# A change to a kernel

A Trainium2 kernel in raw Bass. Each change is traced through the code before it is run; then its result is given, and at the end why.

## The inputs

From the reference program:

~~~python
D_MODEL = 1024
BATCH = 1
SEQ = 256
DEPTH = 1
CTX_LEN = 256
GRID_W = 64
D_MIX = 1024
HEAD_DIM = 64
N_Q_HEADS = 8
N_KV_HEADS = 2
Q_PER_KV = N_Q_HEADS // N_KV_HEADS
D_ATTN = N_Q_HEADS * HEAD_DIM
D_KV = N_KV_HEADS * HEAD_DIM
N_GM_GROUPS = 8
GM_GROUP_DIM = 64
D_GM = N_GM_GROUPS * GM_GROUP_DIM
CHUNK = 128
Q_BLOCK = 128
D_IN = D_ATTN + 2 * D_KV + 2 * D_GM
ROPE_THETA = 10000.0
N_EXPERTS = 16
CAPACITY_FACTOR = 2
EXPERT_FF = 2048
EPS = 1e-6
FF_HALF = 2816
F_GROUPS = 4
F_GROUP_DIM = 128
F_WIDTH = F_GROUPS * F_GROUP_DIM
M_HEADS = 4
M_HEAD_DIM = 256
M_WIDTH = M_HEADS * M_HEAD_DIM
CONV_K = 3
N_ADA = 9
COL_F = 0
COL_Q = COL_F + F_WIDTH
COL_K = COL_Q + M_WIDTH
COL_V = COL_K + M_WIDTH
COL_O = COL_V + M_WIDTH
COL_GATES = COL_O + M_WIDTH
COL_BR = COL_GATES + 4 * M_HEADS
IN_WIDTH = COL_BR + 2 * D_MODEL
DEPTH_3 = 2
N_META = 16
N_MIXERS = 2
RMS_EPS = 1e-6
MLA_HEADS = 8
QK_NOPE = 128
QK_ROPE = 64
V_HEAD = 128
Q_LORA = 384
KV_LORA = 256
ROPE_BASE = 10000.0
def setup_inputs(seed=0):
    out = dict(first_inputs(seed))
    for name, value in second_inputs(seed + 1).items():
        if name != "x":
            out[name + "_2"] = value
    for name, value in third_inputs(seed + 2).items():
        if name != "x":
            out[name + "_3"] = value
    return out
def setup_inputs(seed=0):
    import zlib
    import numpy as np
    out = dict(_drawn_inputs(seed))
    spreads = {}
    factors = {'q_gain': 8.0,
     'k_gain': 8.0,
     'v_gain': 3.889,
     'b_s': 4.027,
     'conv_b_2': 8.0,
     'a_norm_g_3': 8.0,
     'a_q_norm_g_3': 8.0,
     'a_kv_norm_g_3': 8.0,
     'b_norm_g_3': 41.22,
     'b_conv_b_3': 55.306,
     'b_b_rg_3': 64.0,
     'b_b_ig_3': 64.0,
     'final_norm_g_3': 169.095}
    for name, (base, spread) in spreads.items():
        noise = np.random.default_rng([zlib.crc32(name.encode()), seed]).standard_normal(out[name].shape)
        drawn = base * np.exp(spread * noise) if base else spread * noise
        out[name] = __import__('jax').numpy.asarray(drawn.astype(out[name].dtype))
    for name, factor in factors.items():
        out[name] = (out[name] * factor).astype(out[name].dtype)
    return out
~~~

## The kernel

This version passes the check below. Parts that the changes do not touch are left out, as marked.

~~~python
from contextlib import ExitStack
import numpy as np
import concourse.bass as bass
from concourse import mybir
F32 = mybir.dt.float32
F32R = mybir.dt.float32r
ALU = mybir.AluOpType
ACT = mybir.ActivationFunctionType
AX = mybir.AxisListType.X
D = 1024
NSLOT = 8
BIG = 12626
# ... lines 13 to 48 left out
    def at(self, *name):
        if not self.final:
            return self.names.get(name, (self.sem["v"], 1))
        return self.names[name]
# ... lines 53 to 60 left out
class Ring:
    def __init__(self, sems):
        self.sem = sems
        self.slot, self.value, self.before = {}, {}, {}
# ... lines 65 to 72 left out
        before, self.owner[i] = self.owner[i], name
        self.count[i] += 16 * loads
        self.slot[name], self.value[name], self.before[name] = i, self.count[i], before
# ... lines 76 to 80 left out
    def landed(self, name):
        return self.sem[self.slot.get(name, 0)], self.value.get(name, 16)
def steps(g, n):
    for _ in range(n):
        if next(g, None):
            break
# ... lines 87 to 89 left out
def both(a, b, n=1):
# ... lines 91 to 100 left out
def _build(nc, I, out, ctx):
# ... lines 102 to 112 left out
    big = sb("big", [128, BIG])
    cols = sb("cols", [128, NCOL])
    K = sb("K", [128, NCONST])
    cs_flat = sb("cs", [128, 64])
    mraw = sb("mraw", [128, 512])
    mcol1 = sb("mcol1", [128, 48, 2])
    mcol2 = sb("mcol2", [128, 72, 2])
    AB = sb("AB", [128, 64])
    AB2 = sb("AB2", [128, 72])
    BO = sb("BO", [128, 36])
    st = sb("st", [128, 64])
    tmpT = sb("tmpT", [128, 2, 512])
    tmp_row = tmpT[:, :, :].rearrange("p a b -> p (a b)")
    PB = [ctx.enter_context(nc.psum_tensor(f"pb{i}", [128, 512], F32)) for i in range(8)]
    T = Tally({"v": sem("vector_done"), "a": sem("scalar_done"), "g": sem("pool_done"), "t": sem("tensor_done")})
    R = Ring([sem(f"slot{i}_landed") for i in range(NSLOT)])
    at, last, landed = T.at, T.last, R.landed
    once = {n: sem(n + "_landed") for n in ("consts", "cols", "x", "ctx", "ctx_2", "ctx_2_again", "b_v", "meta", "mask3")}
    stored = sem("out_stored")
    cs = cs_flat[:, 0:32].rearrange("p (i k c) -> p i k c", i=2, k=8)
    def V(*names):
        return T.done("v", *names)
    def A(*names):
        return T.done("a", *names)
    def P(*names):
        return T.done("t", *names)
    def G(*names):
        return T.done("g", *names)
# ... lines 141 to 143 left out
    ident, ones = k("ident"), k("ones")
    def col(name, i=0, n=1):
        return cols[:, CO[name] + i:CO[name] + i + n]
# ... lines 147 to 161 left out
    def slot(name, n=2048, pat=None, parts=128, **dims):
        ap = ring[0:parts, R.slot.get(name, 0), 0:n]
        return ap.rearrange(pat, **dims) if pat else ap
    def load(sp, name, src, n, pat=None, hold=False, parts=128, **dims):
        i, before = R.place(name, hold, 1)
        if before is not None:
            sp.wait_ge(*at("free", before))
        sp.dma_start(slot(name, n, pat, parts, **dims), src).then_inc(R.sem[i], 16)
# ... lines 170 to 175 left out
    def XT(kk, c, n=128):
# ... lines 177 to 239 left out
        i, before = R.place(("s", c), False, 2)
# ... lines 241 to 280 left out
    def act_root(act, name, s, waits=(), scale=1.0):
# ... lines 282 to 299 left out
    def pe_turning(pe, name, tiles, regions, xn, waits=(), ends=(), b0=0):
        for w in waits:
            pe.wait_ge(*at(*w))
        for kk in range(8):
# ... lines 304 to 318 left out
        for kk, _ in enumerate(pe_turning(pe, *args, **kw)):
# ... lines 320 to 331 left out
        for kk in range(8):
# ... lines 333 to 344 left out
    def act_turn(act, name, regions, waits=()):
# ... lines 346 to 348 left out
        for kk in range(8):
# ... lines 350 to 359 left out
    def pe_rows(pe, name, tiles, nk, s0, b0, operand, col0, ready, waits=lambda i, j: (), between=None, order=None):
# ... lines 361 to 399 left out
        dve.tensor_tensor(rb(n, w)[1], x, rb(n, w)[0].bitcast(F32), ALU.subtract).then_inc(*V(("lowR", name, n)))
# ... lines 401 to 446 left out
    def pool_post(pool, name, nt, tmp, x0=0, waits=()):
# ... lines 448 to 486 left out
    def dve_squares2(dve, name, junk, s0=16):
# ... lines 488 to 501 left out
        for kk in range(6):
# ... lines 503 to 510 left out
        for kk in (6, 7):
# ... lines 512 to 515 left out
    def act_turn2(act, name, a, s, c0=0):
        for kk in range(8):
            if kk < 6:
                act.wait_ge(*at("turned", name, kk))
            act.activation(halves2(name, kk, c0)[0], vT[:, kk % 4, :], ACT.Copy).then_inc(*A(("highT", name, kk)))
            if kk in (3, 4):
                act.wait_ge(*at("turn", name, 3))
                act.wait_ge(*at("XT", name, kk - 1))
                if s is None:
                    act.activation(vT[:, (kk + 3) % 4, :], turn2_bank(kk + 3), ACT.Copy, scale=a(kk + 3)).then_inc(*A(("turned", name, kk + 3)))
                else:
                    act.activation(vT[:, (kk + 3) % 4, :], turn2_bank(kk + 3), ACT.Identity, bias=s(kk + 3), scale=a(kk + 3)).then_inc(
# ... lines 528 to 531 left out
        for kk in range(6):
# ... lines 533 to 550 left out
    def dve_post2(dve, name, row, banks, tmp, waits, ends):
        def product(i, j):
# ... lines 553 to 557 left out
            dve.tensor_tensor(tmp[2 * i + j], PB[banks[2 * i + j]][:, :], row[:, 512 * j:512 * j + 512], ALU.mult).then_inc(
                *V(("product", name, i, j), *(ends if i and j else [])))
        def add(i, j):
            x = X[:, i, 512 * j:512 * j + 512]
            dve.scalar_tensor_tensor(x, tmp[2 * i + j], st[:, i:i + 1], x, ALU.mult, ALU.add).then_inc(*V(("added", name, i, j)))
        for w in waits:
# ... lines 564 to 571 left out
        add(0, 1)
        dve_rstd(dve, (name, 1), st[:, 1:2])
        dve.wait_ge(*last("v"))
# ... lines 575 to 582 stand in the diff
        return PB[6 if v == TWO else 7]
    def gemv_raw(v):
        return tmpT[:, 0, :] if v == TWO else mraw[:, :]
    def sp_gemv(sp, group):
        for v in group:
# ... lines 588 to 594 stand in the diff
    def pe_gemv(pe, group, waits):
        def pick(v):
            pe.wait_ge(*at("mraw", v))
            raw, rows_ = gemv_raw(v), ident.rearrange("p (j c) -> p j c", j=4)[:, :, 0:2]
            for i in range(4):
                if v == TWO:
# ... lines 601 to 608 left out
        for v in group:
# ... lines 610 to 612 left out
            for w in waits.get(v, ()):
                pe.wait_ge(*at(*w))
            which, n = int(v[0] == "ada"), gemv_units(v)
            for u in range(n):
                s = slot((v, u))
                pe.wait_ge(*landed((v, u)))
# ... lines 619 to 622 left out
                e.then_inc(*P(("free", (v, u))))
# ... lines 624 to 627 left out
    def act_gemv(act, group, before=None):
        for v in group:
            n = gemv_units(v)
            for u in range(n):
                if u + 1 == n and v != TWO:
                    act.wait_ge(*at("free", (v, n - 1)))
                    if before:
                        act.wait_ge(*at("pick", before))
                    act.activation(gemv_raw(v), gemv_bank(v)[:, :], ACT.Copy).then_inc(*A(("mraw", v)))
                    before = v
                yield u + 1 == n
            if v == TWO:
                act.wait_ge(*at("free", (v, n - 1)))
                act.activation(gemv_raw(v), gemv_bank(v)[:, :], ACT.Copy).then_inc(*A(("mraw", v)))
    def dve_gemv(dve, group):
        def add(v):
            c, q = 16 * v[1], 2 if v == TWO else 4
            dve.wait_ge(*at("pick", v))
            dve.tensor_tensor((mcol1 if v[0] == "mod" else mcol2)[:, c:c + 4 * q, :].rearrange("p (j i) c -> p i j c", i=4),
                              gemv_bank(v)[:, 0:32].rearrange("p (i j c) -> p i j c", i=4, c=2)[:, :, 0:q, :],
                              col("b_mod" if v[0] == "mod" else "b_ada_2", c, 4 * q).rearrange("p (j i) -> p i j", i=4)[
                                  :, :, :, None].to_broadcast([128, 4, q, 2]), ALU.add).then_inc(*V(("mcol", v)))
        owed = []
        for v in group:
            if owed and v != TWO:
                add(owed.pop())
            for u in range(gemv_units(v)):
                yield u + 1 == gemv_units(v)
# ... lines 656 to 661 stand in the diff
    xn_1 = take(4, D)
    TL4 = [(X[:, i, :], 128, i, 128 * i) for i in range(4)]
    REG_1 = [(0, 256, lambda q: AB[:, q:q + 1], lambda q: mcol1[:, q, 0:1]),
# ... lines 665 to 673 left out
    gt1 = big[:, 7296:8320]
# ... lines 675 to 683 left out
    wrA = big[:, 8320:8448].rearrange("p (a n) -> p a n", a=8)
    shift_row = big[:, 12544:12560]
# ... lines 686 to 695 left out
    def sp_first(sp):
# ... lines 697 to 704 left out
        g2 = sp_gemv(sp, MOD[1:] + ADA)
        for q in range(8):
# ... lines 707 to 709 left out
                sp.dma_start(X[:, 2:4, :], I["ctx_2"].rearrange("a (t p) d -> p (a t) d", p=128)).then_inc(once["ctx_2"], 16)
            if q == 4:
# ... lines 712 to 718 stand in the diff
        for h in range(8):
            steps(g2, 2)
        R.let_go("ws")
        R.let_go("gains")
        load(sp, "router", I["w_router"][0].rearrange("(a p) n -> p a n", p=128), 128, "p (a n) -> p a n", a=8)
# ... lines 724 to 727 left out
    def turned1(e, kk, zs=(0, 1)):
        for z in zs:
            e.wait_ge(*at("turned", "h1", kk, z))
    def pe_first(pe):
        pe.wait_ge(*at("cs"))
# ... lines 733 to 751 left out
        g2 = pe_gemv(pe, MOD[1:] + ADA, {MOD[1]: [("turned", "h1", 7, 1)], ADA[0]: [("qkv_out", 0)]})
        for q in range(4):
            h, l = chunk(q)
            for part in (0, 1):
                for a in range(2):
# ... lines 757 to 759 left out
                    for i in ((0, 1), (0, 3, 1, 2))[part]:
                        if part == 0:
                            mm3(pe, PB[i][:, :], XT(kk, 128 * i), (h[:, a, 0:512], l[:, a, 0:512]), kk == 0, kk == 7)
                            continue
                        if kk == 0 and i:
                            turned1(pe, 1 if i == 3 else 3, ((1,), (1,), (0,))[i % 3])
# ... lines 766 to 772 stand in the diff
        def turned(i):
            if i < 2:
                pe.wait_ge(*at("qT", 0) if i else at("kv_out", 2))
                pe.wait_ge(*at("qp", i))
                for c in range(4):
                    e = pe.transpose(PB[4][:, 128 * c:128 * c + 128], qp[:, 128 * c:128 * c + 128], ident)
# ... lines 779 to 781 left out
            pe.transpose(PB[3][:, 0:128], kp if i < 2 else nrm[:, 512:640], ident).then_inc(*P(("kp_turned", i)))
        left = {(0, 1): ("qkv_out", 0), (1, 0): ("qkv_out", 1), (1, 1): ("kv_out", 0)}
        for q in range(4):
            h, l = chunk(4 + q)
            for a in range(2):
# ... lines 787 to 790 left out
                for i in range(2):
                    for j in range(2):
                        if kk == 0 and (i, j) in left:
                            pe.wait_ge(*at(*left[i, j]))
# ... lines 795 to 801 stand in the diff
        for n in range(16):
            i, r = n // 2 % 2, 64 * (n % 2)
            if n >= 4:
                pe.wait_ge(*at("mx1", n - 4))
            elif n != 1:
# ... lines 807 to 811 left out
        def gt_row(z):
# ... lines 813 to 815 left out
            pe.matmul(PB[5 + z][:, :], ones, gt_diag, start=True, stop=True).then_inc(*P(("row", "gt", z)))
# ... lines 817 to 871 left out
        def gating():
            for i in range(2):
# ... lines 874 to 882 left out
                e.then_inc(*P(("mixed", i), *([("free", "ws")] if i else [])))
# ... lines 884 to 899 left out
        pe.wait_ge(*landed("router"))
        pe.wait_ge(*at("mcol", MOD[2]))
        for kk in range(8):
            e = pe.matmul(PB[5][:, 0:16], mcol1[:, 24 + kk, 0:1].to_broadcast([128, 128]), router()[:, kk, :], start=kk == 0, stop=kk == 7)
        e.then_inc(*P(("shift_row",)))
# ... lines 905 to 908 left out
    def act_first(act):
# ... lines 910 to 912 left out
        for i, (l, c) in enumerate((("c", "c_ctx"), ("c_2", "c_ctx_2"))):
            act.activation(cs[:, i, :, 0], col(l, 0, 8), ACT.Silu).then_inc(*A())
            act.activation(cs[:, i, :, 1], col(c, 0, 8), ACT.Silu).then_inc(*A(*([("cs",)] if i else [])))
        act.wait_ge(*at("ones"))
# ... lines 917 to 923 left out
        for kk in range(8):
# ... lines 925 to 929 left out
            act.activation(v[:, 256:512], PB[TB[p][1]][:, 256 * a:256 * a + 256], ACT.Identity, bias=REG_1[1][3](kk),
                           scale=REG_1[1][2](kk)).then_inc(*A(("turned", "h1", kk, 1)))
            act.wait_ge(*last("a"))
            act.wait_ge(*at("turned", "h1", kk, 0))
            act.activation(HH[:, kk, :], v, ACT.Copy).then_inc(*A(("highT", "h1", kk)))
            if kk in (1, 3):
                sp_.upto(kk // 2)
        g2 = act_gemv(act, MOD[1:] + ADA, MOD[0])
# ... lines 938 to 944 stand in the diff
        def turned(i):
            if i < 2:
                act.wait_ge(*at("qp_turned", i))
                act.activation(qT1[:, :, 128 * i:128 * i + 128], PB[4][:, :].rearrange("p (c t) -> p c t", c=4), ACT.Copy,
                               scale=-0.125).then_inc(*A(("qT", i)))
            act.wait_ge(*at("kp_turned", i))
            act.activation(kT1[:, 128 * i:128 * i + 128], PB[3][:, 0:128], ACT.Copy).then_inc(*A(("kT", i)))
# ... lines 952 to 958 stand in the diff
        turned(3)
        act.wait_ge(*at("gm"))
# ... lines 961 to 964 left out
        for z in range(2):
            act.wait_ge(*at("row", "gt", z))
            act.activation(gt1[:, 512 * z:512 * z + 512], PB[5 + z][:, :], ACT.Copy).then_inc(*A(("rowed", "gt", z)))
        for j in (0, 2):
            q = MBC[j]
            act.wait_ge(*at("mb", q))
            act.activation(mbc[:, 2 * q:2 * q + 2, :], PB[4 + j % 2][:, :].rearrange("p (h t) -> p h t", h=2), ACT.Copy).then_inc(*A(("mbc", q)))
        def weights(t):
            for z in range(2):
                x = pT1[t % 2][:, 2 * z:2 * z + 2, :]
                act.wait_ge(*at("sub1", t, z))
                act.activation(x, x, ACT.Exp, scale=-1.0).then_inc(*A(("p1", t, z)))
        def o_high(g):
            act.wait_ge(*at("o_turned", g))
            act.activation(HH[:, g:g + 3:2, 0:256], PB[6][:, :].rearrange("p (c t) -> p c t", c=2), ACT.Copy).then_inc(*A(("o1_high", g)))
        def gating():
            for i in range(2):
                act.wait_ge(*last("a"))
                act.activation(tmp_row[:, 0:512], gm[:, i, 512:1024], ACT.Square, scale=512 ** -0.5, accum_out=st[:, 40 + i:41 + i]).then_inc(*A(("squares", "vv", i)))
            act_root(act, "vv", st[:, 40:42])
            for i in range(2):
# ... lines 986 to 988 left out
                act.activation(HH[:, 4:8, 128 * i:128 * i + 128], PB[6][:, :].rearrange("p (c t) -> p c t", c=4), ACT.Copy).then_inc(*A(("gated_high", i)))
# ... lines 990 to 1003 left out
    def dve_first(dve):
# ... lines 1005 to 1009 left out
        dve.memset(st[:], 1.0).then_inc(*V(("ones",)))
# ... lines 1011 to 1015 left out
        for i in range(2):
            dve.scalar_tensor_tensor(AB[:, 8 * i:8 * i + 8], mcol1[:, 8:16, i], 1.0, col("g_mix", 0, 8), ALU.add, ALU.mult).then_inc(
# ... lines 1018 to 1031 left out
            if p < 2:
                sp_.upto(p)
        g2 = dve_gemv(dve, MOD[1:] + ADA)
# ... lines 1035 to 1041 stand in the diff
        cos, sin = ([k("rope1")[:, 64 * i + 32 * z:64 * i + 32 * z + 32] for i in range(2)] for z in range(2))
        junk = pT1[0].rearrange("p a b -> p (a b)")
        gains = slot("gains", 1152)
        def norms():
            for i in range(4):
# ... lines 1047 to 1059 left out
                dve.tensor_tensor(dst.rearrange("p (h d) -> p h d", d=64), src.rearrange("p (h d) -> p h d", d=64),
                                  ss[:, :, None].to_broadcast([128, nh, 64]), ALU.mult).then_inc(*V())
                dve.wait_ge(*landed("gains"))
# ... lines 1063 to 1071 left out
                for c, (f1, f2, op) in enumerate(((cc, si, ALU.subtract), (si, cc, ALU.add))):
# ... lines 1073 to 1079 left out
                    dve.tensor_tensor(kp.rearrange("p (h c d) -> p c h d", c=2, d=32)[:, c], t1_1[:, 8:10], t2_1[:, 8:10], op).then_inc(
                        *V(*([("kp", i)] if c else [])))
                yield
# ... lines 1083 to 1089 stand in the diff
        steps(row, 1)
        for n in range(16):
            h = n // 4 + 4 * (n % 2)
# ... lines 1093 to 1107 left out
        def weights(t):
            for z in range(2):
# ... lines 1110 to 1116 left out
                dve.tensor_tensor(pT1[t % 2][:, 2 * z:2 * z + 2, :], half_bank(t, z)[:, :].rearrange("p (s t) -> p s t", s=2),
                                  mbc[:, head(t), None, :].to_broadcast([128, 2, 256]), ALU.subtract).then_inc(*V(("sub1", t, z)))
        def divided(g):
            dve.wait_ge(*at("pv1", 4 * g + 3))
            for i in range(2):
# ... lines 1122 to 1125 left out
                dve.tensor_tensor(o_1[i].rearrange("p (f q d) -> p q f d", f=2, d=64)[:, 2 * g:2 * g + 2], o[:, :, :, 0:64],
                                  rs[:, :, :, None].to_broadcast([128, 2, 2, 64]), ALU.mult).then_inc(*V(*([("o_1", g)] if i else [])))
# ... lines 1128 to 1131 left out
        def gating():
            dve_rstd(dve, "vv", st[:, 40:42])
            dve.wait_ge(*last("v"))
            for i in range(2):
# ... lines 1136 to 1140 left out
                dve.tensor_tensor(vv.rearrange("p (g d) -> p g d", g=8), PB[6][:, :].rearrange("p (g d) -> p g d", g=8),
                                  col("b_s", 0, 8)[:, :, None].to_broadcast([128, 8, 64]), ALU.add).then_inc(*V())
# ... lines 1143 to 1165 left out
        dve.tensor_tensor(wrA, router(), AB[:, 16:24, None].to_broadcast([128, 8, 16]), ALU.mult).then_inc(*V(("wrA",), ("free", "router")))
# ... lines 1167 to 1201 left out
    aff = take(2, 16)
    slotT = take(2, 16)
    hTf = act_[:, 0:2048].rearrange("p (a b) -> p a b", a=8)
# ... lines 1205 to 1279 left out
        for kk in range(8):
# ... lines 1281 to 1382 left out
    def dve_ctx(dve, sp_):
# ... lines 1384 to 1390 left out
                dve.tensor_tensor(hid_c, sl_c, PB[2][:, :], ALU.mult).then_inc(*V(("glu", "fc", p)))
# ... lines 1392 to 1455 left out
        for u in range(2, 10):
# ... lines 1457 to 1462 left out
            if u % 2 == 0:
                dve.wait_ge(*at("keys_c", h))
                for f in range(2):
# ... lines 1466 to 1470 left out
                    dve.tensor_scalar(o, pad_c[:, 0:256], col("conv_w_2", ci), col("conv_b_2", ci), ALU.mult, ALU.add).then_inc(*V())
                    for j in (1, 2):
                        dve.wait_ge(*last("v"))
                        dve.scalar_tensor_tensor(o, pad_c[:, j:j + 256], col("conv_w_2", 16 * j + ci), o, ALU.mult, ALU.add).then_inc(
                            *V(*([("k_c", h)] if f and j == 2 else [])))
            else:
# ... lines 1477 to 1479 left out
                dve.tensor_tensor(vac[h][:, :, 0:256], PB[2][:, :].rearrange("p (i n) -> p i n", i=2),
                                  bvc[:, None, 256 * h:256 * h + 256].to_broadcast([128, 2, 256]), ALU.add).then_inc(*V(("v_out_c", h)))
# ... lines 1482 to 1489 left out
    def sp_experts(sp, g2):
# ... lines 1491 to 1516 left out
        load(sp, "gf", I["rows"][:, RO["g_final"]:RO["g_final"] + 1024], 1024)
    def moe_bank(x, i, j):
        return 2 * i + j if x == 15 else 3
    def pe_experts(pe, g2):
        def x_turned(i):
            pe.wait_ge(*at("x1", i))
            pe.wait_ge(*at("wrA"))
            for b in range(2):
                for r in range(4):
                    kk = 4 * b + r
                    e = pe.transpose(PB[(4, 0)[i] + b][:, 128 * r:128 * r + 128], X[:, i, 128 * kk:128 * kk + 128], ident)
                e.then_inc(*P(("x_turned", i, b)))
        def route(i):
            for kk in range(8):
                if kk % 4 == 0:
                    pe.wait_ge(*at("xT", i, kk // 4))
                e = pe.matmul(PB[(6, 2)[i]][:, 0:16], hTf[:, kk, 128 * i:128 * i + 128], wrA[:, kk, :], start=kk == 0, stop=kk == 7)
            e.then_inc(*P(("routed", i)))
        steps(g2, 1)
        x_turned(0)
        steps(g2, 1)
        x_turned(1)
# ... lines 1539 to 1541 left out
        pe.wait_ge(*at("aff"))
        for i in range(2):
            e = pe.transpose(PB[4][0:16, 128 * i:128 * i + 128], aff[:, i, :], ident)
# ... lines 1545 to 1547 left out
        for i in range(2):
            e = pe.transpose(PB[4][:, 16 * i:16 * i + 16], rW[:, 128 * i:128 * i + 128], ident[0:16, 0:16])
# ... lines 1550 to 1558 left out
        for kk in range(8):
# ... lines 1560 to 1568 left out
        def scatter_weights(i):
            for q in range(4):
# ... lines 1571 to 1574 left out
                e.then_inc(*P(("gg_turned", i, q), *([("free", "gs")] if i and q == 3 else [])))
# ... lines 1576 to 1582 left out
        turn = pe_turning(pe, "ctx", TLC, REG_C, xn_c, waits=[("xe", 1, 6), ("xe", 1, 7)], b0=4)
        for x in range(16):
            for half, name in ((0, "w1"), (1, "w3")):
                if x:
                    pe.wait_ge(*at("ye", x - 1, half))
                for kk in range(8):
                    steps(ctx_units, len(units(x, 8 * half + kk)))
                    s = slot((name, x, kk))
                    pe.wait_ge(*landed((name, x, kk)))
# ... lines 1592 to 1596 left out
                    e.then_inc(*P(("free", (name, x, kk)), *([("up", x, half)] if kk == 7 else [])))
# ... lines 1598 to 1628 left out
    def act_experts(act, sp_, g2):
        ctx_units = act_ctx(act, sp_)
        act_ready(act)
        for i in range(2):
            act.wait_ge(*at("x1", i))
            act.wait_ge(*last("a"))
            act.activation(junk_1, X[:, i, :], ACT.Square, scale=1.0 / 32, accum_out=st[:, 16 + i:17 + i]).then_inc(*A(("squares", "h2", i)))
            for b in range(2) if i == 0 else ():
                act.wait_ge(*at("x_turned", 0, b))
                act.activation(hTf[:, 4 * b:4 * b + 4, 0:128], PB[4 + b][:, :].rearrange("p (k t) -> p k t", k=4), ACT.Copy).then_inc(
# ... lines 1639 to 1643 left out
        act.activation(aff, aff, ACT.Exp).then_inc(*A(("exp_aff",)))
# ... lines 1645 to 1647 left out
        act.activation(xh, xn_2, ACT.Copy).then_inc(*A(("xh",)))
        run(g2)
        def gathered(z, kk):
            o, c0, c1 = ((PB[2 + kk // 4][:, 128 * (kk % 4):128 * (kk % 4) + 128], 0, 128), (PB[4 + kk % 2][:, 0:384], 128, 512))[z]
            act.activation(xeT[:, kk, c0:c1], o, ACT.Identity, bias=mcol1[:, 24 + kk, 0:1], scale=AB[:, 16 + kk:17 + kk]).then_inc(
                *A(("xe", z, kk)))
        act.wait_ge(*at("gathered", 0, 0))
        for kk in range(4):
            gathered(0, kk)
        def scatter_weights(i):
            for q in range(4):
                act.wait_ge(*at("gg_turned", i, q))
                act.activation(gT[:, 4 * q:4 * q + 4, 128 * i:128 * i + 128], PB[2 + q % 2][:, :].rearrange("p (r t) -> p r t", r=4),
                               ACT.Copy).then_inc(*A(("gT", i, q)))
        for x in range(16):
# ... lines 1663 to 1668 left out
            act.activation(sil, PB[0][:, :], ACT.Silu).then_inc(*A(("silu", x)))
# ... lines 1670 to 1685 left out
                run(act_row(act, "gr_c", gr_c, 4))
        act_roots2(act, "xf", [big[:, 4096:5120], big[:, 4096:4608]], lambda i, j: [("moe", 15, i, j)], ready=True, s0=24)
    def ng(i):
# ... lines 1689 to 1700 stand in the diff
            dve.wait_ge(*at("x_turned", 1, b))
            dve.tensor_copy(hTf[:, 4 * b:4 * b + 4, 128:256], PB[b][:, :].rearrange("p (k t) -> p k t", k=4)).then_inc(*V(("xT", 1, b)))
        dve_rstd(dve, "h2", st[:, 16:18])
        mx = st[:, 8:10]
        for i in range(2):
            dve.wait_ge(*at("routed", i))
            dve.wait_ge(*at("rstd", "h2"))
            dve.scalar_tensor_tensor(aff[:, i, :], PB[(6, 2)[i]][:, 0:16], st[:, 16 + i:17 + i], shift_row, ALU.mult, ALU.add).then_inc(*V())
        dve.wait_ge(*last("v"))
        dve.tensor_reduce(mx, aff, AX, ALU.max).then_inc(*V())
        dve.wait_ge(*last("v"))
        dve.tensor_tensor(aff, aff, mx[:, :, None].to_broadcast([128, 2, 16]), ALU.subtract).then_inc(*V(("logits",)))
        dve_scaled(dve, "h2", TL2, lambda i: xn_2[:, i, :])
        dve.wait_ge(*at("exp_aff"))
        dve.tensor_reduce(mx, aff, AX, ALU.add).then_inc(*V())
# ... lines 1716 to 1718 left out
        dve.tensor_tensor(aff, aff, mx[:, :, None].to_broadcast([128, 2, 16]), ALU.mult).then_inc(*V(("aff",)))
# ... lines 1720 to 1738 left out
        for z, e0, e1 in ((0, 0, 4), (1, 4, 16)):
            for i in range(2):
                dve.tensor_tensor(posr[:, i, 32 * e0:32 * e1].rearrange("p (e s) -> p e s", s=32), slotT[:, i, e0:e1, None].to_broadcast(
                    [128, e1 - e0, 32]), k("slot")[:, None, :].to_broadcast([128, e1 - e0, 32]), ALU.is_equal).then_inc(*V(*([("pos", z)] if i else [])))
# ... lines 1743 to 1746 left out
        for kk in range(4, 8):
            gathered(0, kk)
        def scatter_weights(i):
            dve.wait_ge(*at("pos", 1))
            dve.wait_ge(*(at("gg_turned", 0, 3) if i else free_before("gs")))
            for c in range(4):
                dve.tensor_tensor(gg_view()[:, :, c, :], pos[:, i, :].rearrange("p (e s) -> p e s", e=16),
                                  aff[:, i, :, None].to_broadcast([128, 16, 32]), ALU.mult).then_inc(*V(*([("gg", i)] if c == 3 else [])))
# ... lines 1755 to 1779 left out
            dve.tensor_tensor(sil, sil, PB[1][:, :], ALU.mult).then_inc(*V(("glu", x)))
# ... lines 1781 to 1811 left out
    def act_meta(act, name):
# ... lines 1813 to 1820 left out
        act.activation(xm, X[0:16, 2, :], ACT.Square, scale=1.0 / 32, accum_out=s).then_inc(*A())
# ... lines 1822 to 1824 left out
        act.activation(xm, X[0:16, 2, :], ACT.Copy, scale=s).then_inc(*A(("xn", name, 2)))
    def pe_meta(pe, name, b):
        pe.wait_ge(*at("xn", name, 2))
        for kk in range(8):
# ... lines 1829 to 1834 left out
    def act_high_meta(act, name):
        act.wait_ge(*at("turned", name, "meta"))
        act.activation(HH[:, :, 0:16], vm, ACT.Copy).then_inc(*A(("highT", name, "meta")))
    def pool_low_meta(pool, name):
        pool.wait_ge(*at("highT", name, "meta"))
        pool.tensor_tensor(HL[:, :, 0:16], vm, HH[:, :, 0:16].bitcast(F32), ALU.subtract).then_inc(*G(("XT", name, "meta")))
# ... lines 1841 to 1853 left out
    class Half:
        def __init__(self, name, nt, nn, pre, sh, gates, s0, x_from):
# ... lines 1856 to 1860 left out
            self.tmp = [take(512), take(512)]
            self.products = [flat[:, 2048 + 512 * i:2560 + 512 * i] for i in range(4)]
            self.sl = [tmp_row[:, 0:256], self.tmp[1][:, 0:256]]
            self.up = [tmp_row[:, 256:512], self.tmp[1][:, 256:512]]
            self.tiles = [(X[:, i, :], 128, 16 + i, 128 * i) for i in range(nn)]
            self.regions = [(256 * z, 256 * z + 256, (lambda q, p=p: AB2[:, 8 * p + q:8 * p + q + 1]),
                             (lambda q, z=z: mcol2[:, sh * 8 + q, z:z + 1])) for z, p in enumerate(pre[:nn // 2])]
            self.rows = [(name, "row", z) for z in range(len(gates))]
        def row(self, z):
            return slot("gr_" + self.name)[:, D * z:D * z + D]
    fa = Half("fa", 2, 2, (0,), 0, (AB2[:, 40:48],), s_ffa, lambda i, j: [("xf", i, j)] + ([] if i else [("added", "fc", 1, 1)]))
    fb = Half("fb", 2, 2, (4,), 6, (AB2[:, 64:72],), s_ffb, lambda i, j: [("added", "wo2", i, j)])
    def sp_half(sp, F):
# ... lines 1874 to 1879 stand in the diff
        R.let_go("gr_" + F.name)
    def pe_half(pe, F):
        name, T_ = F.name, F.T
        pe_turn2(pe, name, F.xn)
        def rows():
            for z in range(len(F.gates)):
                yield from pe_row(pe, F.rows[z], F.tmp[0], 3, [])
        gen = rows()
        for p in range(11):
            for q in range(2):
                c = F.s0 + 2 * p + q
# ... lines 1891 to 1901 left out
                for f in range(2):
                    b = 4 * (p % 2) + 2 * q + f
                    if p >= 2:
                        pe.wait_ge(*at("summed", name, p - 2, q, f))
# ... lines 1906 to 1911 stand in the diff
                        e = both_columns(pe, PB[b], h[:, kk, 128 * f:128 * f + 128], l[:, kk, 128 * f:128 * f + 128], kk)
                    e.then_inc(*P(("ffn", name, p, q, f), *([("used", c)] if f else [])))
            if p <= 2 * len(F.gates):
# ... lines 1915 to 1925 stand in the diff
        act_turn2(act, name, *F.regions[0][2:])
        def rows():
# ... lines 1928 to 1930 left out
        for p in range(11):
            if p == 10:
                for n in range(2):
                    act_operand(act, name, n, F.hid[:, n, :], T_, [("glu", name, 0, n)])
            for q in range(2):
                sp_.upto(F.s0 + 2 * p + q + 1)
                if q == 0:
# ... lines 1938 to 1948 stand in the diff
            if n % 2 == 0:
# ... lines 1950 to 1955 stand in the diff
        dve_norm2(dve, name, F.xn)
        dve_turn2(dve, name, *F.regions[0][2:])
        def rows():
            for z in range(len(F.gates)):
                yield from dve_row(dve, F.rows[z], F.gates[z], F.tmp[0], [("row", F.rows[z - 1], 1)] if z else [])
        gen = rows()
        for p in range(11):
# ... lines 1963 to 1965 left out
            for q in range(2):
                sp_.upto(F.s0 + 2 * p + q + 1)
                for f in range(2):
                    if p and not q:
                        dve.wait_ge(*at("glu", name, p - 1, f))
# ... lines 1971 to 1976 stand in the diff
                    dve.tensor_tensor(F.hid[:, 2 * p + f, :], F.sl[f], F.up[f], ALU.mult).then_inc(*V(("glu", name, p, f)))
            steps(gen, 1)
            if F is fb and p == 4:
                dve_rstd(dve, ("norm", "a3", 2), st[0:16, 18:19])
            if p == 6:
                dve_decay_input(dve) if F is fa else dve_decay(dve)
        for n in range(22):
            if 1 <= n < 21:
# ... lines 1985 to 1990 stand in the diff
        dve_post2(dve, name, F.row(0), list(range(4)), F.products, [("rowed", F.rows[-1], 1)], [("free", "gr_" + name)])
    m0, o0 = chunk_at["merge"], chunk_at["out"]
    REG_M = (lambda q: AB2[:, 16 + q:17 + q]), (lambda q: mcol2[:, 24 + q, 0:1])
    xn_m = big[:, 0:2048].rearrange("p (a b) -> p a b", a=2)
# ... lines 1995 to 2000 left out
    gate_rows = [big[0:36, 2594 + 256 * i:2850 + 256 * i] for i in range(8)]
# ... lines 2002 to 2046 left out
    def pe_mixer(pe):
        pe_turn2(pe, "mx", lambda i: xn_m[:, i, :])
        h_, l_ = chunk(s_mix)
        for kk in range(8):
# ... lines 2051 to 2243 left out
        pe_rows(pe, "wo2", 2, 8, o0, [4, 6], lambda n: rb(n, 256), lambda i: 128 * i, lambda n: [("lowR", "wo2", n)],
                waits=lambda i, j: [("merge" if i else "sigmoid", 3, j, 1)])
    def act_mixer(act, sp_):
# ... lines 2247 to 2274 left out
        def proj(h):
            z = h % 2
            def silu(x, names):
# ... lines 2278 to 2690 left out
    def pe_third(pe):
# ... lines 2692 to 2821 left out
        pe_rows(pe, "wo3", 3, 8, s_3 + 8, [0, 2, 4], lambda n: rb(n, T3), lambda i: TL[i][2], lambda n: [("lowR", "wo3", n)],
                waits=lambda i, j: [("key", 7, j)] if i == 0 else [("masked", 7, i), ("masked", 7, 0), ("pT3", 7)], order=(2, 0, 1))
# ... lines 2824 to 2873 left out
        pe_rows(pe, "wob", 2, 8, s_3 + 22, [0, 2], lambda n: rb(n, T3), lambda i: TL[i][2], lambda n: [("lowR", "wob", n)],
                waits=lambda i, j: [("g_out", i, j)])
    def act_third(act, sp_):
# ... lines 2877 to 2962 left out
        def silu(p):
# ... lines 2964 to 3015 left out
    def dve_third(dve, sp_):
# ... lines 3017 to 3202 left out
        for i in range(2):
            dve_rstd(dve, ("norm", "out", i), st[:, 16 + i:17 + i])
            if i == 0:
                dve.wait_ge(*landed("fg"))
            dve.wait_ge(*last("v"))
            dve.scalar_tensor_tensor(xo[:, i, 0:512], X[:, i, 0:512], st[:, 16 + i:17 + i], slot("fg", 1024)[:, 0:512], ALU.mult, ALU.mult).then_inc(
# ... lines 3209 to 3211 left out
        g2 = sp_first(sp)
# ... lines 3213 to 3218 left out
        g2 = pe_first(pe)
# ... lines 3220 to 3225 left out
        sp_, g2 = act_first(act)
# ... lines 3227 to 3231 left out
    def vector_program(dve):
        sp_, g2 = dve_first(dve)
        dve_experts(dve, sp_, g2)
        dve_half(dve, fa, sp_)
# ... lines 3236 to 3238 left out
    def pool_program(pool):
        pool.wait_ge(*at("xh"))
        pool.tensor_tensor(xl, xn_2, xh.bitcast(F32), ALU.subtract).then_inc(*G(("xl",)))
# ... lines 3242 to 3247 stand in the diff
        pool_turn2(pool, "b3", 16)
        for g, p in enumerate(PAIRS):
            pool.wait_ge(*at("ri", g, 1, 1))
            pool.tensor_tensor(bl3[:, p, :], bl3[:, p, :], uT[:, p, :], ALU.mult).then_inc(*G(("iu", g)))
        for i in range(2):
            pool.wait_ge(*at("x4", i, 1))
            if i == 0:
                pool.wait_ge(*landed("fg"))
            pool.tensor_tensor(xo[:, i, 512:1024], X[:, i, 512:1024], slot("fg", 1024)[:, 512:1024], ALU.mult).then_inc(*G(("xg", i)))
    for e in (None, nc):
        if e is not None:
# ... lines 3259 to 3335 left out
    arrays, I = {}, {}
    for name, a in arrays_of(inputs).items():
        arrays[f"in_{name}"] = a
        I[name] = nc.dram_tensor(f"in_{name}", a.shape, mybir.dt.from_np(a.dtype), kind="ExternalInput").ap()
# ... lines 3340 to 3343 left out
~~~

## The check

Each version is built for the chip and then run in the instruction-level simulator with its race detector on. The run must end, and the outputs must be finite and agree with the reference within bounds. A version can fail by a data race, a semaphore race, a deadlock, NaN or inf, wrong values, a read of memory that it has not written, or a refusal by the build. The simulator fills memory that was never written with NaN and refuses most reads of bytes that still belong to an earlier tile.

## Change 1, to the kernel above

~~~diff
--- before.py
+++ after.py
@@ -575,8 +575,9 @@
         add(1, 0)
         add(1, 1)
     MOD = [("mod", nb) for nb in range(3)]
-    ADA = [("ada", nb) for nb in range(5)]
-    TWO = ("ada", 4)
+    ADA = [("ada", nb) for nb in range(3)]
+    TWO = ("ada", 2)
+    FILL = (0, 1, 1, 2, 2, 2, 2)
     def gemv_units(v):
         return 4 if v == TWO else 8
     def gemv_bank(v):
@@ -588,7 +589,7 @@
             w, nb = I["w_mod" if v[0] == "mod" else "w_ada_2"][0], v[1]
             for u in range(gemv_units(v)):
                 if v == TWO:
-                    load(sp, (v, u), w[256 * u:256 * u + 256, 8192:9216].rearrange("(a p) n -> p a n", p=128), 2048, "p (a n) -> p a n", a=2)
+                    load(sp, (v, u), w[256 * u:256 * u + 256, 4096:5120].rearrange("(a p) n -> p a n", p=128), 2048, "p (a n) -> p a n", a=2)
                 else:
                     load(sp, (v, u), w[128 * u:128 * u + 128, 2048 * nb:2048 * nb + 2048], 2048)
                 yield u + 1 == gemv_units(v)
@@ -656,6 +657,85 @@
             owed.append(v)
         for v in owed:
             add(v)
+    def late_columns(b, u):
+        w = I["w_ada_2"][0][128 * u:128 * u + 128, :]
+        return w[:, 6144:8192] if b else w[:, 5120:9216].rearrange("p (a n) -> p a n", n=1024)[:, 0:4:3, :]
+    LATE_AT = {1 + 4 * k // 3: k for k in range(16)}
+    def sp_late(sp, t):
+        if t not in LATE_AT:
+            return
+        b, u = divmod(LATE_AT[t], 8)
+        if b:
+            load(sp, ("late", b, u), late_columns(b, u), 2048)
+        else:
+            load(sp, ("late", b, u), late_columns(b, u), 2048, "p (a n) -> p a n", a=2)
+    def late_total(b):
+        return ((big[:, 6656:8192], 0, 1536), (mraw[:, :], 1536, 2048)) if b else ((big[:, 3584:5632], 0, 2048),)
+    def act_late(act, t):
+        if t not in LATE_AT:
+            return
+        b, u = divmod(LATE_AT[t], 8)
+        part = slot(("late", b, u))
+        act.wait_ge(*landed(("late", b, u)))
+        if u:
+            act.activation(part, part, ACT.Copy, scale=cs[:, 1, u, 0:1]).then_inc(*A(("late", b, u)))
+            return
+        for total, x, y in late_total(b):
+            act.activation(total, part[:, x:y], ACT.Copy, scale=cs[:, 1, u, 0:1]).then_inc(
+                *A(*([("late", b, u), ("free", ("late", b, u))] if y == 2048 else [])))
+    def pool_late(pool):
+        for b in range(2):
+            for u in range(1, 8):
+                pool.wait_ge(*at("late", b, u))
+                pool.wait_ge(*(at("late_total", b, u - 1) if u > 1 else at("late", b, 0)))
+                for total, x, y in late_total(b):
+                    pool.tensor_tensor(total, total, slot(("late", b, u))[:, x:y], ALU.add).then_inc(
+                        *G(*([("late_total", b, u), ("free", ("late", b, u))] if y == 2048 else [])))
+    def late_bank(b):
+        return PB[4] if b else PB[3]
+    def pe_late_sum(pe, b):
+        pe.wait_ge(*at("late_total", b, 7))
+        pe.wait_ge(*at("summed", "fa", 9 if b else 6, 0 if b else 1, 0 if b else 1))
+        for j in range(4):
+            total = late_total(b)[j // 3 if b else 0][0]
+            e = pe.matmul(late_bank(b)[32 * j:32 * j + 32, :], ones[:, 0:32], total[:, 0:512] if b and j == 3 else total[:, 512 * j:512 * j + 512],
+                          start=True, stop=True)
+        e.then_inc(*P(("late_sum", b)))
+    def pe_late_pick(pe, b):
+        pe.wait_ge(*at("late_raw", b))
+        if b == 0:
+            pe.wait_ge(*at("summed", "fa", 8, 1, 1))
+        for i in range(4):
+            e = pe.matmul(late_bank(b)[:, 8 * i:8 * i + 8].rearrange("p (j c) -> p j c", c=2), fa.tmp[0][:, 128 * i:128 * i + 128],
+                          ident.rearrange("p (j c) -> p j c", j=4)[:, :, 0:2], start=True, stop=True)
+        e.then_inc(*P(("late_pick", b)))
+    def pe_late_last(pe):
+        yield
+        yield
+        pe_late_sum(pe, 1)
+        yield
+        yield
+        yield
+        pe_late_pick(pe, 1)
+        yield
+    def act_late_raw(act, b):
+        act.wait_ge(*at("late_sum", b))
+        if b:
+            act.wait_ge(*at("late_pick", 0))
+        act.activation(fa.tmp[0], late_bank(b)[:, :], ACT.Copy).then_inc(*A(("late_raw", b)))
+    def dve_late_out(dve, b):
+        dve.wait_ge(*at("late_pick", b))
+        for c, j0, nj in ((48, 0, 4),) if b else ((40, 0, 2), (64, 2, 2)):
+            dve.tensor_tensor(mcol2[:, c:c + 4 * nj, :].rearrange("p (j i) c -> p i j c", i=4),
+                              late_bank(b)[:, 0:32].rearrange("p (i j c) -> p i j c", i=4, c=2)[:, :, j0:j0 + nj, :],
+                              col("b_ada_2", c, 4 * nj).rearrange("p (j i) -> p i j", i=4)[:, :, :, None].to_broadcast([128, 4, nj, 2]),
+                              ALU.add).then_inc(*V(*([("late_out", b)] if c != 40 else [])))
+        dve.wait_ge(*at("late_out", b))
+        if b:
+            dve.scalar_tensor_tensor(AB2[:, 32:40], mcol2[:, 56:64, 0], 1.0, ng(4), ALU.add, ALU.mult).then_inc(*V())
+        else:
+            dve.tensor_tensor(AB2[:, 56:64], mcol2[:, 40:48, 0], ng(3), ALU.mult).then_inc(*V())
+            dve.scalar_tensor_tensor(AB2[:, 64:72], mcol2[:, 64:72, 0], 0.5, ng(5), ALU.mult, ALU.mult).then_inc(*V())
     xv = I["x"].rearrange("a (t p) d -> p (a t) d", p=128)
     xc = I["ctx"].rearrange("a (t p) d -> p (a t) d", p=128)
     take = arena()
@@ -712,7 +792,7 @@
                 load(sp, "gains", I["rows"][:, 0:1152], 1152, hold=True)
             load_chunk(sp, q + 1)
             if q:
-                steps(g2, 3)
+                steps(g2, FILL[q - 1])
         for n in range(8):
             steps(g2, 1)
         load(sp, "ws", I["w_sT"], 1024, "p (g i) -> p g i", hold=True, g=8)
@@ -766,7 +846,7 @@
                         e = mm3(pe, PB[2 + i][:, 0:256], XT(kk, 128 * i), (h[:, a, 512:768], l[:, a, 512:768]), kk == 0, kk == 7)
             e.then_inc(*P(("used", q), *([("qkv",)] if q == 3 else [])))
             if q:
-                steps(g2, 3)
+                steps(g2, FILL[q - 1])
             else:
                 turned1(pe, 5)
                 turn(3)
@@ -795,7 +875,7 @@
                         e = mm3(pe, PB[GB[2 * i + j]][:, :], XT(kk, 128 * i), (h[:, a, 512 * j:512 * j + 512], l[:, a, 512 * j:512 * j + 512]),
                                 kk == 0, kk == 7)
             e.then_inc(*P(("used", 4 + q), *([("gm",)] if q == 3 else [])))
-            steps(g2, 3)
+            steps(g2, FILL[3 + q])
             if q in (1, 2):
                 turned(q - 1)
         turned(3)
@@ -938,7 +1018,7 @@
         for q in range(4):
             sp_.upto(q + 1)
             if q:
-                steps(g2, 3)
+                steps(g2, FILL[q - 1])
         act.wait_ge(*at("qkv"))
         for i in range(2):
             act.activation(qkv[:, i, 0:512], PB[i][:, :], ACT.Copy).then_inc(*A(("qkv_out", i)))
@@ -952,7 +1032,7 @@
         act_ready(act)
         for q in range(4):
             sp_.upto(5 + q)
-            steps(g2, 3)
+            steps(g2, FILL[3 + q])
             act_root(act, ("qk", q), st[:, 16:16 + (10 if q < 2 else 2)], [("qk_sums", q)], 1.0 / 64)
             if q:
                 turned(q - 1)
@@ -1035,7 +1115,7 @@
         for q in range(4):
             sp_.upto(q + 1)
             if q:
-                steps(g2, 3)
+                steps(g2, FILL[q - 1])
         dve.wait_ge(*at("qkv"))
         for i in range(4):
             dve.tensor_copy(qkv[:, i, 512:768], PB[2 + i][:, 0:256]).then_inc(*V(("kv_out", i)))
@@ -1083,7 +1163,7 @@
         nm = norms()
         for q in range(4):
             sp_.upto(5 + q)
-            steps(g2, 3)
+            steps(g2, FILL[3 + q])
             steps(nm, (2, 1, 2, 1)[q])
         run(nm)
         row = dve_row(dve, "gt", mcol1[:, 16:24, 0], gt_diag, [])
@@ -1689,12 +1769,10 @@
         return col("norm_g_2", 8 * i, 8)
     def dve_ada_scales(dve):
         dve.wait_ge(*at("mcol", TWO))
-        for i, (g, ch, which) in enumerate(((0, 1, 0), (0, 1, 1), (2, 4, 0), (2, 4, 1), (4, 7, 0))):
+        for i, (g, ch, which) in enumerate(((0, 1, 0), (0, 1, 1), (2, 4, 0), (2, 4, 1))):
             dve.scalar_tensor_tensor(AB2[:, 8 * i:8 * i + 8], mcol2[:, 8 * ch:8 * ch + 8, which], 1.0, ng(g), ALU.add, ALU.mult).then_inc(*V())
         for i, (g, ch, which) in enumerate(((1, 2, 0), (1, 2, 1))):
             dve.scalar_tensor_tensor(AB2[:, 40 + 8 * i:48 + 8 * i], mcol2[:, 8 * ch:8 * ch + 8, which], 0.5, ng(g), ALU.mult, ALU.mult).then_inc(*V())
-        dve.tensor_tensor(AB2[:, 56:64], mcol2[:, 40:48, 0], ng(3), ALU.mult).then_inc(*V())
-        dve.scalar_tensor_tensor(AB2[:, 64:72], mcol2[:, 64:72, 0], 0.5, ng(5), ALU.mult, ALU.mult).then_inc(*V(("ab_2",)))
     def dve_experts(dve, sp_, g2):
         ctx_units = dve_ctx(dve, sp_)
         for b in range(2):
@@ -1874,6 +1952,8 @@
         R.place("gr_" + F.name, True, 0)
         for c in range(F.s0 + 1, F.s0 + 34):
             load_chunk(sp, c)
+            if F is fa:
+                sp_late(sp, c - F.s0)
             if c == s_ffb + 4:
                 sp.wait_ge(*at("den", 3, 1, 1))
                 sp.dma_start(X[0:16, 2, :], I["meta_tokens_3"]).then_inc(once["meta"], 16)
@@ -1906,6 +1986,10 @@
                     if (q, f) == (1, 1) and p % 2 == 0 and 2 <= p <= 2 * len(F.gates) + 2:
                         z = (p - 2) if p < 2 * len(F.gates) + 2 else p - 3
                         pe.wait_ge(*at("rowed", F.rows[z // 2], z % 2))
+                    if F is fa and (p, q, f) == (7, 1, 0):
+                        pe_late_sum(pe, 0)
+                    if F is fa and (q, f) == (1, 1) and p in (8, 10):
+                        pe.wait_ge(*at("late_raw" if p == 8 else "late_out", 0))
                     for kk in range(8):
                         if f == 0 and kk % 4 == 0:
                             pe.wait_ge(*at("low", c, kk // 4))
@@ -1915,11 +1999,14 @@
                 if p:
                     pe.wait_ge(*at("glu", name, p - p % 2, 1))
                 steps(gen, 1)
+            if F is fa and p == 9:
+                pe_late_pick(pe, 0)
         if F is fb:
             pe.wait_ge(*at("glu", name, 9, 1))
             pe_meta(pe, "a3", 4)
         pe_rows(pe, name, F.nt, 22, F.s0 + 22, [2 * i for i in range(F.nt)], lambda n: rb(n, T_), lambda i: 128 * i,
-                lambda n: [("lowR", name, n)], waits=lambda i, j: [("glu" if i else "silu", name, 10, j)])
+                lambda n: [("lowR", name, n)], waits=lambda i, j: [("glu" if i else "silu", name, 10, j)],
+                between=(lambda g=pe_late_last(pe): steps(g, 1)) if F is fa else None)
     def act_half(act, F, sp_):
         name, T_ = F.name, F.T
         act_norm2(act, name, F.xn, F.x_from)
@@ -1938,11 +2025,15 @@
                     for f in range(2):
                         act.wait_ge(*at("summed", name, p, 0, f))
                         act.activation(F.sl[f], F.sl[f], ACT.Silu).then_inc(*A(("silu", name, p, f)))
+                if F is fa:
+                    act_late(act, 2 * p + q)
             if p == 0:
                 act.wait_ge(*free_before("gr_" + name))
             steps(gen, 1)
             if F is fb and p == 4:
                 act_meta(act, "a3")
+            elif F is fa and p == 8:
+                act_late_raw(act, 0)
         for n in range(22):
             if 1 <= n < 21:
                 act_operand(act, name, n + 1, F.hid[:, n + 1, :], T_, [("glu", name, (n + 1) // 2, (n + 1) % 2)])
@@ -1950,6 +2041,8 @@
                 sp_.upto(F.s0 + 23 + n // 2)
             if F is fb and n == 6:
                 act_high_meta(act, "a3")
+            if F is fa and n == 9:
+                act_late_raw(act, 1)
         act_post2(act, name, list(range(4)))
     def dve_half(dve, F, sp_):
         name, T_ = F.name, F.T
@@ -1971,6 +2064,10 @@
                     dve.wait_ge(*at("ffn", name, p, q, f))
                     bank = PB[4 * (p % 2) + 2 * q + f]
                     dve.tensor_reduce((F.up if q else F.sl)[f], bank[:, :].rearrange("p (z t) -> p t z", z=2), AX, ALU.add).then_inc(*V(("summed", name, p, q, f)))
+                if F is fa and (p, q) == (10, 0):
+                    dve_late_out(dve, 0)
+                if F is fa and (p, q) == (7, 1):
+                    dve.wait_ge(*at("late_sum", 0))
                 for f in range(2 * q):
                     dve.wait_ge(*at("silu", name, p, f))
                     dve.wait_ge(*at("summed", name, p, 1, f))
@@ -1985,6 +2082,8 @@
                 dve_operand(dve, name, n + 1, F.hid[:, n + 1, :], T_)
             if n % 2 == 0:
                 sp_.upto(F.s0 + 23 + n // 2)
+            if F is fa and n == 16:
+                dve_late_out(dve, 1)
             if F is fb and n == 5:
                 dve.wait_ge(*at("ffn", name, 10, 1, 1))
                 dve_turn_meta(dve, "a3", 4)
@@ -3242,6 +3341,8 @@
         pool_post(pool, "fc", 2, tmp_c, 2, [(once["ctx_2_again"], 16)])
         for name in ("fa", "mx", "fb"):
             pool_turn2(pool, name)
+            if name == "fa":
+                pool_late(pool)
         pool_low_meta(pool, "a3")
         pool_turn2(pool, "a3", 16)
         pool_low_meta(pool, "b3")
~~~

### Trace

1. Inventory in diff order.
   - ADA shrinks to 3 groups, and TWO becomes ("ada", 2). FILL is added, and TWO's load takes columns 4096:5120.
   - The late_* helpers add 16 ring loads. They total into big[3584:5632], big[6656:8192] and mraw, use PB[3] and PB[4], stage in fa.tmp[0], and write mcol2 40:72 and AB2 32:40 and 56:72.
   - Six sites replace `steps(g2, 3)` with FILL entries on SP, PE, ACT and DVE.
   - dve_ada_scales loses three products and the name "ab_2".
   - sp_half, pe_half, act_half and dve_half gain hooks for fa. The Pool program runs `pool_late` after fa's turn.

2. Do the columns still cover 0:9216? ADA 0 and 1 give 0:4096 (channels 0 to 31). TWO has c = 32 and q = 2, so channels 32:40, matching 4096:5120. Late b = 0 takes blocks 0 and 3 of 5120:9216, which are 5120:6144 and 8192:9216 (channels 40:48 and 64:72). Late b = 1 takes 6144:8192 (channels 48:64). Nothing is missing.

3. Is the late arithmetic right? Each part is scaled by `cs[:, 1, u, 0:1]`, Pool adds the parts, and the ones matmul sums over partitions into 32-row strips. The pick reads rows 32j and 32j+1, which are equal, so both `c` entries hold the value for which = 0. The printed readers of channels 40 to 71 use index 0. Output column 8i+2j+c goes to channel 4j+i, as the rearranges say. For b = 1, j = 0..2 gives j // 3 = 0 (1536 columns) and j = 3 takes mraw. Shapes agree.

4. Are the engines and memories legal? Pool touches only big, mraw and ring slots, all SBUF. PE writes PSUM strips starting at 0/32/64/96. DVE reads one PSUM tensor plus one SBUF column tensor and writes SBUF. All are allowed.

5. Are late loads and consumers aligned? LATE_AT keys are 1, 2, 3, 5, 6, 7, 9, 10, 11, 13, 14, 15, 17, 18, 19, 21. ACT calls with t = 2p+q from 0 to 21, so k = 0 (t = 1), k = 7 (t = 10) and k = 15 (t = 21) are all met. Pool waits both on `late(b,u)` and on its previous total, so the eight Q7 cores are not relied upon for order. The u = 0 slot is freed by ACT, the others by Pool.

6. PB[3]: `pe_late_sum(0)` stands before (7,1,0) and waits for summed 6,1,1, whose bank is 0+2+1 = 3. The next FFN use of bank 3 is (8,1,1), which waits for late_raw 0. ACT issues that copy at the end of its p = 8, needing only late_sum 0 and the (8,0,f) sums before it. The pick after p = 9 waits for summed 8,1,1, and (10,1,1) waits for late_out 0, which DVE makes in (10,0). No cycle appears, and no two engines meet in the bank.

7. PB[4]: the last FFN use is p = 9, q = 0, f = 0, and its sum is waited for. The row products use banks 0 to 3. fa.tmp[0] is rewritten only after late_pick 0. The arena addresses behind `take` are left out, so overlap of big[3584:5632] or big[6656:8192] cannot be decided.

8. Does the early filler still deliver MOD[1] for the "gt" row? steps() stops after a True. FILL gives 0, 1, 1, 2, 2, 2, 2, so units 1 to 8 end at the sixth entry and the seventh performs units 9 and 10. `dve_gemv` adds MOD[1] on entering unit 9, before `dve_row(dve, "gt", mcol1[:, 16:24, 0], ...)`. This closes.

9. Where does TWO now fall? The old group had 52 units: 19 in the q loops, then 8 single steps gave 27, then eight steps of 2 (one cut at 32) gave 42. PE's two single steps in pe_experts gave 44. TWO began at unit 49, so it came after those steps. The new group has 36 units: 10, then 18, then 20, 22, 24, 26, 28, 30, 32, 34. TWO is units 33 to 36. The SP filler loops are printed (`for n in range(8)`, `for h in range(8): steps(g2, 2)`); the matching PE lines are left out and taken as mirrored. Then `steps(g2, 1)` twice around x_turned issues units 35 and 36.

10. Which memory does TWO hold meanwhile? `return PB[6 if v == TWO else 7]`. The routing matmul writes `PB[(6, 2)[i]][:, 0:16]` with `start=kk == 0`, so route(0) is in bank 6. It needs xT, which DVE and ACT make after x_turned, so route(0) is issued after both single steps and hence after TWO's last unit.

11. Could ACT have copied TWO out before route(0)? Its copy to `gemv_raw(TWO)` sits after TWO's last yield, so it needs a call beyond unit 36. The printed call is `run(g2)`, placed after `act.activation(aff, aff, ACT.Exp)` and the xh copy. The exponential consumes the logits that route(0) produced. The filler in act_first reaches only 34. So the copy follows route(0), and the first 16 columns of TWO's sum have been replaced by routing values.

12. Is there an earlier collision? In pe_first, TWO's units 33 and 34 come at h = 7. Bank 6 also carries the o_turned transposes (`o_high` reads PB[6]) and the gated transposes. Any of these issued after h = 7 replaces the partial sum. The Trainium skill's PSUM page says a first_mm write clears the bits of the whole bank in its quadrants and overwrites, with no error raised. The printed `waits` dictionary names only MOD[1] and ADA[0], so it gives TWO no protection; lines 610 to 612 are left out.

13. Would this be a race rather than wrong values? The clobbering writes are PE after PE in program order, and matmuls complete in order. DVE reads aff after "routed", and ACT's copy follows the exponential, so those accesses are ordered. A race would need an ACT read of bank 6 still open at h = 7, and the waits there are not printed. A DVE read of bank 6 still open there would do as well. A hang would need an unseen TWO wait on the logits.

14. What would the damage reach? TWO feeds mcol2 32:40, which scales AB2 16:32 through `(2, 4, 0), (2, 4, 1)`, the mixer's pre-norm scales. Routing values in the picked columns would be finite and would spread to the output.

15. Weighing: the late path closes wherever it is printed. The shortened group moves TWO's accumulation in PB[6] ahead of route(0), while its evacuation stays behind the softmax exponential. This rests on PE's left-out filler matching SP's. The forecast is finite wrong values, with a bank 6 race or a hang as lesser possibilities.

Verdict before the run: it gives wrong values (chance of passing: 42 in 100).

### Result

The version failed with a data race.

~~~text
PsumBankConflict: PSUM bank conflict (core 0): Activation READ(pb6) and the earlier PE WRITE(pb6) both use PSUM bank 6, partitions 0-31, and nothing orders them: the earlier instruction is PE instruction #605 and engine Activation is only synchronized with PE instructions through #604.
Prior Instruction I-2135 :  PE Matmult wait:S[slot2_landed]>=128 out=[dt.float32@pb6_set:[[512, 32], [1, 512]]] in=[dt.float32@ring_set+4096:[[16384, 128], [1, 512]], dt.float32@cs_set+16:[[64, 128], [1, 32]]] start_tensor_calc=True stop_tensor_calc=False tile_size=(128, 32) tile_position=(0, 0) 
Current Instruction I-12755 : ACT Activation wait:S[tensor_done]>=117 out=[dt.float32r@HHL_set:[[8192, 128], [1024, 2], [1, 256]]] in=[dt.float32@pb6_set:[[512, 128], [1, 512]], 0, 1, 0] func=ActivationFunctionType.Copy  update:S[scalar_done]++1
~~~

## Trying a fix

Steps 12 and 13 found it: `TWO` starts in PB[6] while an ACT read there is open. PE #605 (I-2135) is likely its starting matmul; I-12755 is `o_high`'s copy, ordered only through #604. The repair must return `TWO` to its former place in all four generators.

~~~diff
--- before.py
+++ after.py
@@ -579,4 +579,7 @@
     TWO = ("ada", 2)
     FILL = (0, 1, 1, 2, 2, 2, 2)
+    def held_back(v):
+        for i in range(7 if v == TWO else 0):
+            yield i in (0, 6)
     def gemv_units(v):
         return 4 if v == TWO else 8
@@ -587,4 +590,5 @@
     def sp_gemv(sp, group):
         for v in group:
+            yield from held_back(v)
             w, nb = I["w_mod" if v[0] == "mod" else "w_ada_2"][0], v[1]
             for u in range(gemv_units(v)):
@@ -612,4 +616,5 @@
                 pick(owed[-1])
                 pe.wait_ge(*at("mcol", owed.pop()))
+            yield from held_back(v)
             for w in waits.get(v, ()):
                 pe.wait_ge(*at(*w))
@@ -630,4 +635,5 @@
         for v in group:
             n = gemv_units(v)
+            yield from held_back(v)
             for u in range(n):
                 if u + 1 == n and v != TWO:
@@ -653,4 +659,5 @@
             if owed and v != TWO:
                 add(owed.pop())
+            yield from held_back(v)
             for u in range(gemv_units(v)):
                 yield u + 1 == gemv_units(v)
~~~

The first empty step ends the filler at h = 7, two more fill the single steps around `x_turned`, and four stand for old units 45 to 48. `TWO` then starts where it did in the passing kernel, clear of `o_high`, gating and `route(0)`. This rests on left-out fillers matching SP's. The new risks are the changed ring occupancy and a late-path fault that this one hid, above all in the undecided `big` overlaps. Chance of passing: 70 in 100.

The patched version passed the check.

The pass confirms that delaying `TWO` removes the conflict; on a chip the patched version was not run. It cures the fault by placement, not by a wait, and gives up `TWO`'s early start for seven empty steps, a count resting on left-out fillers. "The repair must return" is too strong: any order that puts `TWO`'s first matmul after `o_high`'s read removes this conflict, though `TWO` must also keep PB[6] to itself until its copy, clear of the gating transposes and `route(0)`. "Steps 12 and 13 found it" is too strong as well: step 12 looked at later PE writes, and step 13 left the open read undecided. That I-2135 is the start of `TWO` is settled by its operands: `gemv_bank` gives PB[6] to `TWO` alone, and `cs_set+16` with `start_tensor_calc=True` belongs to its unit 0. The four `held_back` hunks were not tested apart.

## Why change 1 failed

The rule is the message's, and the Trainium skill's PSUM page agrees: a TensorE write and a ScalarE read in one bank and quadrant can collide unless ordered. A wait on `o_turned` orders the copy behind the transposes, but nothing made PE's next start matmul wait for `o1_high`. Before the change, `TWO` was units 49 to 52 and the fillers stopped at 42, then 44, with PE's left-out fillers taken to match SP's. It therefore came behind waits that order it after `o_high`'s copy; the deciding ones are not printed.

A run on a chip could go wrong too, whenever the two accesses meet. The start matmul can also overwrite partitions 0-31 before they are copied.

The trace in hindsight. Step 13 named a right condition and then left it open: "A race would need an ACT read of bank 6 still open at h = 7, and the waits there are not printed." That condition was met. Step 12 asked only which PE transposes might follow, not whether ACT had finished reading the transposes issued before. The printed `act.wait_ge(*at("o_turned", g))` orders only PE before ACT. Step 15 then ranked the certain-looking later overwrite above the access met first.

Step 1 miscounts the filler sites: the diff replaces `steps(g2, 3)` at seven, one on SP and two each on PE, ACT and DVE, though this did not affect the forecast. In step 6, "needing only" passes over the load for which `act_late` waits at t = 17, ahead of that copy; this did not decide the result either. The counts in steps 8 and 9 agree with the printed fillers. The second fault of steps 10 and 11 is likely real in the failing version, though not run to that point. The patched version likely avoids it as well, since its empty steps take the single steps around `x_turned` and so leave `TWO` where it stood before the change; this rests on left-out lines.

To carry over. When a change moves filler work, recount at which call each group now starts, and check that its matmuls are ordered against every other engine's accesses to the PSUM bank and quadrants they write, not only that PE's own writes are in order.
